# A change to a kernel

A Trainium2 kernel in raw Bass. Each change is traced through the code before it is run; then its result is given, and at the end why.

## The inputs

From the reference program:

~~~python
D_MODEL = 1024
BATCH = 1
SEQ = 128
DEPTH = 2
DEC_BATCH = 1
DEC_SEQ = 128
PAST_LEN = 128
GRID_W = 64
N_EVEN = (DEPTH + 1) // 2
N_ODD = DEPTH // 2
N_DIR = 2
HY_W = D_MODEL // 2
HY_ORDER = 2
HY_BANDS = 16
HY_EMB = 1 + 2 * HY_BANDS
HY_FF = 64
ML_W = D_MODEL // 2
ML_HEADS = 4
ML_HD = ML_W // ML_HEADS
ML_CHUNK = 64
EVEN_IN = 3 * HY_W + 4 * ML_W + N_DIR * 2 * ML_HEADS
ATT_HEADS = 16
ATT_HD = D_MODEL // ATT_HEADS
ATT_KV = 4
ATT_G = ATT_HEADS // ATT_KV
WINDOW = 128
QBLOCK = 128
ROPE_BASE = 10000.0
ODD_IN = (ATT_HEADS + 2 * ATT_KV) * ATT_HD
D_FF = 2816
N_EXPERTS = 8
TOP_K = 2
EPS = 1e-6
NEG = -1e30
kernel_name = "hyena_mlstm_swa_moe_diffusion_step"
~~~

The reference program's inputs, by name, type and shape:

~~~text
x_prompt: float32 [1, 128, 1024]
x_sample: float32 [1, 128, 1024]
state_C: float32 [1, 1, 2, 4, 128, 128]
state_n: float32 [1, 1, 2, 4, 128]
state_m: float32 [1, 1, 2, 4]
cache_k: float32 [1, 1, 4, 128, 64]
cache_v: float32 [1, 1, 4, 128, 64]
c: float32 [1, 1024]
c_ctx: float32 [1024]
norm1_g: float32 [2, 1024]
norm2_g: float32 [2, 1024]
w_ada: float32 [2, 1024, 6144]
b_ada: float32 [2, 6144]
ev_w_in: float32 [1, 1024, 3600]
ev_conv: float32 [1, 3, 1536]
hy_w1: float32 [1, 33, 64]
hy_b1: float32 [1, 64]
hy_w2: float32 [1, 64, 64]
hy_b2: float32 [1, 64]
hy_w3: float32 [1, 64, 2048]
hy_freq: float32 [1, 2, 64]
hy_d: float32 [1, 2, 512]
ml_b_gate: float32 [1, 2, 2, 4]
ml_norm_g: float32 [1, 4, 128]
ev_w_out: float32 [1, 1024, 1024]
ff_w1: float32 [1, 1024, 2816]
ff_w3: float32 [1, 1024, 2816]
ff_w2: float32 [1, 2816, 1024]
at_w_qkv: float32 [1, 1024, 1536]
at_q_g: float32 [1, 64]
at_k_g: float32 [1, 64]
at_sink: float32 [1, 16]
at_w_out: float32 [1, 1024, 1024]
moe_w_router: float32 [1, 1024, 8]
moe_b_router: float32 [1, 8]
moe_w1: float32 [1, 8, 1024, 2816]
moe_w3: float32 [1, 8, 1024, 2816]
moe_w2: float32 [1, 8, 2816, 1024]
~~~

## The kernel

This version passes the check below. Parts that the changes do not touch are left out, as marked.

~~~python
from contextlib import ExitStack
import concourse.bass as bass
import numpy as np
from concourse import mybir
ALU = mybir.AluOpType
ACT = mybir.ActivationFunctionType
F32 = mybir.dt.float32
F32R = mybir.dt.float32r
I32 = mybir.dt.int32
AX = mybir.AxisListType.X
P = 128
D = 1024
KD = D // P
G = 2
T = 128
HW = 512
NH = 4
HD = 128
NDIR = 2
# ... lines 20 to 36 left out
def _columns():
    at = 0
    for name, n in (("ident", P), ("prefix", P), ("mask", 2 * P), ("iota", 2 * P), ("shift", 2 * P),
# ... lines 40 to 46 left out
def constants():
# ... lines 48 to 52 left out
    put("ident", np.eye(P))
# ... lines 54 to 56 left out
    put("iota", np.broadcast_to(np.arange(2 * P)[None], (P, 2 * P)).copy())
    put("shift", np.stack([(i[:, None] == i[None, :] - 1), (i[:, None] == i[None, :] + 1)], 1).astype(float))
    n2 = 2 * T
# ... lines 60 to 62 left out
    sin_ny, cos_ny = sinm.copy(), cosm.copy()
# ... lines 64 to 79 left out
    t = np.linspace(0.0, 1.0, T, dtype=f32)[:, None]
    w = (2.0 * np.pi * np.arange(T, dtype=f32)[:, None] / T).astype(f32)
    bands = np.linspace(1e-4, 15, 16, dtype=f32)[None]
    z = np.concatenate([t, np.cos(bands * w), -np.sin(bands * w)], -1)
    put("zt", z.T)
# ... lines 85 to 92 left out
    put("tri", np.broadcast_to((j[None, :] < j[:, None]).astype(float)[None], (P, NE, NE)).copy())
# ... lines 94 to 97 left out
    for d in range(NDIR):
        for f in range(2):
            for g in range(G):
                for h in range(NH):
# ... lines 102 to 104 left out
def trunk(nc, a, o):
    with ExitStack() as ctx:
# ... lines 107 to 109 left out
        def sem(name):
            return ctx.enter_context(nc.semaphore(name))
        bank = [ctx.enter_context(nc.psum_tensor(f"bank{i}", [P, 512], F32)) for i in range(8)]
# ... lines 113 to 115 left out
        x_hi = sb("x_hi", [P, KD, G * T], F32R)
        x_lo = sb("x_lo", [P, KD, G * T], F32R)
# ... lines 118 to 135 left out
        cols = sb("cols", [P, 4, 64])
# ... lines 137 to 146 left out
        PselT = [sb(f"selT{i}", [P, G * T], F32R) for i in range(2)]
        sb("arena_1", [P, 6144 - 5120 - 2 * G * T])
# ... lines 149 to 158 left out
        ident = C("ident")
        modb = adac[:, 0:96].rearrange("p (l j) -> p l j", l=2)
        ngc = adac[:, 96:P].rearrange("p (n k) -> p n k", n=4)
        def ar(at, n):
            return arena[:, at:at + n]
        u = ar(0, 3072).rearrange("p (g n) -> p g n", g=G)
        convw = ar(3072, 4608).rearrange("p (w n) -> p w n", w=3)
        spec = ar(7680, 3072).rearrange("p (o i n) -> p o i n", o=2, i=3)
        vrow = ar(10752, 1024).rearrange("p (g n) -> p g n", g=G)
        sigo = ar(11776, 1024).rearrange("p (g n) -> p g n", g=G)
        qT = ar(12800, 1024).rearrange("p (h n) -> p h n", h=NH)
        kT = ar(13824, 1024).rearrange("p (h n) -> p h n", h=NH)
        hy1 = ar(14848, 2048).rearrange("p (i n) -> p i n", i=4)
        hyT = [Gb[:, :, :].rearrange("p g (i n) -> p (g i) n", i=2), hy1]
        taps = ar(10752, 2048).rearrange("p (i n) -> p i n", i=4)
        mags = ar(12800, 2048).rearrange("p (i n) -> p i n", i=4)
        hyhw3 = arena[0:64, 14848:16896]
        skip = Gb[0:1, 0, 0:1024]
        ada_rows = ar(7680, P)
        gcol = arena[0:16, 0:G * T]
        sinb = ar(0, 1024).rearrange("p (i n) -> p i n", i=8)
        rowq = hy1[0:ROWS, :, :].rearrange("p i n -> p (i n)").rearrange("p (i n) -> p i n", i=16)
        WT = ar(3072, 2048).rearrange("p (c n) -> p c n", c=16)
        ST = ar(5120, 2048).rearrange("p (c n) -> p c n", c=16)
# ... lines 183 to 189 stand in the diff
        rtmp = ar(13056, 1024).rearrange("p (i n) -> p i n", i=4)
        aqT = ar(5632, 2048).rearrange("p (j n) -> p j n", j=8)
        akT = [ar(c, 1024).rearrange("p (v n) -> p v n", v=KV) for c in (7680, 4096)]
        ckd = ar(8704, 512).rearrange("p (v d n) -> p v d n", v=KV, d=2)
        ckT = [ar(c, 512).rearrange("p (v n) -> p v n", v=KV) for c in (9216, 5120)]
        kd = ar(3072, 1024).rearrange("p (g v d n) -> p g v d n", g=G, v=KV, d=2)
        cv = ar(9728, 256)
        Pb = [ar(9984, 1536), ar(11520, 1536)]
        PTb = [ar(13056, 1536), ar(14592, 1536)]
        qkg = ar(16128, 128)
        sinkb = ar(16256, 16)
        Psel = [ar(4096 + 256 * i, 256).rearrange("p (g n) -> p g n", g=G) for i in range(2)]
        acc = ar(8192, 2048).rearrange("p (g n) -> p g n", g=G)
        sa = [ar(10240 + 256 * i, 256) for i in range(2)]
        grow = [ar(10752 + 256 * i, 256) for i in range(2)]
        tmpf = ar(11264, 1024).rearrange("p (i n) -> p i n", i=2)
        rw = ar(12288, 512)
        tmpr = ar(14848, 1024).rearrange("p (i n) -> p i n", i=2)
        slot = [sem(f"slot{i}_filled") for i in range(RAWX)]
        ld_c = sem("ld_cond")
        ld_k = sem("ld_constants")
        ld_x = sem("ld_x")
        ld_a = sem("ld_adaln")
        ac_mm = sem("adaln_constants_turned")
        ac_t = sem("adaln_constants_taken")
        ld_h = sem("ld_hyena")
        ld_h2 = sem("ld_hyena_skip")
        ld_g = sem("ld_gate_rows")
        ld_cw = sem("ld_conv")
        ld_n = sem("ld_states")
        ld_C = sem("ld_state_C")
        ld_mg = sem("ld_mlstm_gain")
        ld_at = sem("ld_attention")
        ld_r = sem("ld_router")
        pz = sem("pool_zeroed")
        dve = sem("dve_chain")
        act = sem("act_chain")
        stored = sem("outputs_stored")
        stored_st = sem("states_stored")
        stored_kv = sem("keys_values_stored")
        cond_ok = sem("cond_silu")
        ada_stg = sem("ada_rows_staged")
        ada_col = sem("ada_columns_made")
        modc_ok = sem("modc_ready")
        f_mm = sem("filter_products")
        f_arg = sem("filter_sine_args")
        f_sin = sem("filter_sines")
        f_tap = sem("filter_taps")
        f_abs = sem("filter_magnitudes")
        f_nrm = sem("filter_normalised")
        f_spec = sem("filter_spectra")
        f_spt = sem("filter_spectra_taken")
        n_rt = sem("norm_root")
# ... lines 243 to 259 left out
        kr_ok = sem("k_rows_turned")
        kw_ok = sem("k_weighted")
        wt_mm = sem("weight_logs")
        wt_ok = sem("weights_exp")
        st_ok = sem("scores_ready")
# ... lines 265 to 273 left out
        cv_ok = sem("conv_done")
# ... lines 275 to 292 left out
        sc_e = sem("probs_ready")
        sk_e = sem("sink_exp")
        pt_mm = sem("probs_turned")
        pt_t = sem("probs_turned_taken")
        pv_mm = sem("values_mixed")
# ... lines 298 to 360 left out
        def raw_slot(n, p=None):
# ... lines 362 to 369 left out
            place = raw[:, s, :] if s < RAW else ar(2048 * (s - RAW), 2048)
# ... lines 371 to 373 left out
        def high_of(eng, n, p=None):
# ... lines 375 to 379 left out
            nc.scalar.copy(w_hi[:, n % SPL, c], place[:, c]).then_inc(hi_ok, 1)
        def low_of(eng, n, p=None):
# ... lines 382 to 425 left out
        STATE_STORES = 16 * (NDIR + 2)
# ... lines 427 to 485 left out
        def _(pool):
            gp = nc.gpsimd
            gp.memset(cond_h0[:, :, G:2 * G].bitcast(F32), 0.0).then_inc(cond_s, 1)
            gp.dma_start(hyw1[:], a["hy_w1"][0]).then_inc(ld_h, 16)
            gp.dma_start(hyp[:, 0:64], a["hy_w2"][0]).then_inc(ld_h, 16)
            gp.dma_start(hyp[:, 64:65], a["hy_b1"].rearrange("a n -> n a")).then_inc(ld_h, 16)
            gp.dma_start(hyp[:, 65:66], a["hy_b2"].rearrange("a n -> n a")).then_inc(ld_h, 16)
            gp.dma_start(hyp[:, 66:68], a["hy_freq"][0].rearrange("a n -> n a")).then_inc(ld_h, 16)
            gp.dma_start(hyhw3, a["hy_w3"][0]).then_inc(ld_h, 16)
            gp.dma_start(ada_rows[0:96, :], a["b_ada"].rearrange("l (j p) -> (l j) p", p=P)).then_inc(ld_a, 16)
            gp.dma_start(ada_rows[96:112, :], a["norm1_g"].rearrange("l (k p) -> (l k) p", p=P)).then_inc(ld_a, 16)
            gp.dma_start(ada_rows[112:128, :], a["norm2_g"].rearrange("l (k p) -> (l k) p", p=P)).then_inc(ld_a, 16)
            gp.dma_start(skip, a["hy_d"].rearrange("a o n -> a (o n)")).then_inc(ld_h2, 16)
            gp.memset(ones[:], 1.0).then_inc(pz, 1)
            gp.memset(gb[:], 0.0).then_inc(pz, 1)
            gp.memset(m0[:], 0.0).then_inc(pz, 1)
            pool.wait_ge(pz, 3)
            for d in range(NDIR):
                for g in range(G):
                    r = 32 * d + 4 * g
                    gp.dma_start(gb[r:r + 4, :], a["ml_b_gate"][0, d].rearrange("f h -> h f")).then_inc(ld_g, 16)
                gp.dma_start(m0[32 * d + 4:32 * d + 8, :],
                             a["state_m"][0, 0, d].rearrange("(h a) -> h a", a=1)).then_inc(ld_g, 16)
                gp.dma_start(nst[:, 4 * d:4 * d + 4], a["state_n"][0, 0, d].rearrange("h n -> n h")
                             ).then_inc(ld_n, 16)
            gp.dma_start(msm[:, 0:64].rearrange("p (k n) -> p k n", k=KD),
                         a["moe_w_router"][0].rearrange("(k p) n -> p k n", p=P)).then_inc(ld_r, 16)
            gp.dma_start(msm[:, 64:72], a["moe_b_router"].to_broadcast([P, NE])).then_inc(ld_r, 16)
# ... lines 514 to 521 stand in the diff
            for odd in range(2):
                other = slice(0, 64) if odd else slice(64, 128)
                gp.memset(akT[odd][other], 0.0).then_inc(az, 1)
                gp.memset(ckT[odd][other], 0.0).then_inc(az, 1)
            for d in range(2):
                gp.dma_start(ckd[:, :, d, :], a["cache_k"][0, 0].rearrange("v s n -> s v n")).then_inc(ld_at, 16)
            gp.dma_start(cv.rearrange("p (v n) -> p v n", v=KV), a["cache_v"][0, 0].rearrange("v s n -> s v n")
                         ).then_inc(ld_at, 16)
            gp.dma_start(qkg[:, 0:64], a["at_q_g"].to_broadcast([P, AHD])).then_inc(ld_at, 16)
            gp.dma_start(qkg[:, 64:128], a["at_k_g"].to_broadcast([P, AHD])).then_inc(ld_at, 16)
            gp.dma_start(sinkb, a["at_sink"].to_broadcast([P, QH])).then_inc(ld_at, 16)
        @block.scalar
        def _(eng):
            sc = nc.scalar
            n_chain = [0]
            def link(ins):
                n_chain[0] += 1
                ins.then_inc(act, 1)
                eng.wait_ge(act, n_chain[0])
            eng.dma_start(condT[:, :, 0:1], a["c_ctx"].rearrange("(k p a) -> p k a", p=P, a=1)).then_inc(ld_c, 16)
# ... lines 542 to 544 left out
            sc.copy(cond_hl[:, :, 0:G], condT[:]).then_inc(cond_ok, 1)
            sc.copy(cond_h0[:, :, 0:G], condT[:]).then_inc(cond_s, 1)
            def high(n):
                high_of(eng, n)
            def stage_row(m):
# ... lines 550 to 552 left out
                sc.copy(stage[:, m % 2, :], ada_bank(m)[0:2 * G, :]).then_inc(ada_stg, 1)
# ... lines 554 to 575 left out
            def take_turned(s, norm):
                if norm is None:
                    for q in range(4):
                        g, h = q // 2, q % 2
                        eng.wait_ge(turned, 4 * s + q + 1)
                        sc.copy(x_hi[:, 4 * h:4 * h + 4, T * g:T * g + T],
# ... lines 582 to 586 left out
                for h in range(2):
                    eng.wait_ge(turned, 4 * s + h + 1)
                    for j in range(4):
                        k = 4 * h + j
                        ins = sc.activation(hF[:, k, 0:T], bank[4 + h][:, P * j:P * j + P], ACT.Identity,
                                            bias=modc[:, l, part, k, 0:1], scale=sca[:, norm, k, 0:1])
                    ins.then_inc(hT_a, 1)
                    if s < 5:
                        eng.wait_ge(hT_a, n + h + 1)
                        k4 = slice(4 * h, 4 * h + 4)
                        sc.copy(x_hi[:, k4, 0:T], hF[:, k4, 0:T]).then_inc(x_h, 1)
                if s < 5:
                    for h in range(2):
                        eng.wait_ge(hT_d, n + h + 1)
                        k4 = slice(4 * h, 4 * h + 4)
                        sc.copy(x_hi[:, k4, T:2 * T], hF[:, k4, T:2 * T]).then_inc(x_h, 1)
            def gate_rows_out(s):
                for q in range(4):
                    eng.wait_ge(gbm, 4 * s + q + 1)
                    sc.copy(Gb[:, q // 2, 512 * (q % 2):512 * (q % 2) + 512], bank[4 + q][:, :]).then_inc(gbt, 1)
# ... lines 607 to 615 left out
            def hidden_high(f, c):
                for g in range(f[0]):
                    b, _, turn = unit_at(f, c, g)
                    eng.wait_ge(h_t, n_unit(f, c, g))
                    sc.copy(g_hi[:, b, :], turn[:, 0:TW]).then_inc(gh_ok, 1)
# ... lines 621 to 636 left out
            for m in range(NB):
# ... lines 638 to 654 left out
                if m >= NB - 2:
                    for q in ((0, 1) if m == NB - 2 else (2, 3, 4, 5)):
                        eng.wait_ge(f_spec, q + 1)
                        sc.copy(spec[:, q // 3, q % 3, :], bank[4 + q % 2][:, :]).then_inc(f_spt, 1)
# ... lines 659 to 663 left out
            def take_gates(b):
                return sc.copy(gcol, b[0:16, 0:G * T])
            def two_heads(dst, i):
                return lambda b: sc.copy(dst[:, 2 * i:2 * i + 2, :], b[:, :].rearrange("p (h n) -> p h n", h=2))
# ... lines 668 to 672 left out
            def block_of(dst, c0):
                return lambda g, b: sc.copy(dst[:, g, c0:c0 + 512], b[:, :])
# ... lines 675 to 684 left out
            take_proj(3, two_heads(kT, 0))
            high(IN0 + 6)
            take_proj(4, two_heads(kT, 1))
# ... lines 688 to 692 left out
            for d in range(NDIR):
# ... lines 694 to 701 left out
            for q in range(4):
                eng.wait_ge(g_colt, 1)
                eng.wait_ge(cv_ok, 6)
                eng.wait_ge(wt_mm, q + 1)
                d, g = q // 2, q % 2
                for h in range(NH):
                    r = 32 * d + 4 * g + h
                    ins = sc.activation(WT[:, 4 * q + h, :], bank[4 + q % 2][:, P * h:P * h + P], ACT.Exp,
                                        bias=cols[:, 0, r:r + 1])
# ... lines 711 to 715 left out
            for d in range(NDIR):
                eng.wait_ge(cs_ok, d + 1)
                sc.copy(cout[:, d, :], bank[4 + d][:, :]).then_inc(cs_t, 1)
            sc.copy(sml[:, 240:248], bank[3][:, 288:296]).then_inc(cs_t, 1)
            eng.wait_ge(hs_q, 1)
            sc.activation(sml[:, 40:48], sml[:, 32:40], ACT.Sqrt, bias=C("eps"), scale=1.0 / HD).then_inc(hs_r, 1)
            eng.wait_ge(cs_t, 3)
            eng.dma_start(o["C"][0, 0].rearrange("d h i j -> i (d h) j"),
                          cout.rearrange("p d (h j) -> p (d h) j", h=NH)).then_inc(stored_st, 16)
# ... lines 725 to 745 left out
            def take_qkv(w):
                def take(g, b):
                    n = 512 if w < 2 else 256
                    sc.activation(sqs[:, g, 512 * w:512 * w + n], b[:, 0:n], ACT.Square)
                    return sc.copy(qkv[:, g, 512 * w:512 * w + 512], b[:, :])
                return take
            def take_queries(w):
                for g in range(G):
                    eng.wait_ge(at_t, 3 + 2 * w + g + 1)
                    sc.copy(aqT[:, 4 * w:4 * w + 4, T * g:T * g + T],
# ... lines 756 to 765 left out
                    gate_rows_out(2)
                    eng.wait_ge(tj_t, 17)
                    eng.dma_start(o["v"][0, 0].rearrange("v s n -> s v n"),
                                  qkv[:, 0, 1280:1536].rearrange("p (v n) -> p v n", v=KV)).then_inc(stored_kv, 16)
                if b == 1:
                    eng.wait_ge(q_ok, 1)
                    eng.dma_start(o["k"][0, 0].rearrange("v s n -> s v n"),
                                  qkv[:, 0, 1024:1280].rearrange("p (v n) -> p v n", v=KV)).then_inc(stored_kv, 16)
            take_queries(1)
            warm(ACT.Exp)
            for v in range(KV):
                b = 3 * (v % 2)
                eng.wait_ge(sc_m, v + 1)
                if v >= 2:
                    eng.wait_ge(pt_mm, 3 * (v - 1))
                for i in range(12):
                    part, h = i // 4, i % 4
                    at = 8 * v + 4 * (part > 0) + h
                    ins = sc.activation(Pb[v % 2][:, P * i:P * i + P], bank[b + part][:, P * h:P * h + P], ACT.Exp,
                                        bias=sml[:, 64 + at:65 + at], scale=AHD ** -0.5,
# ... lines 786 to 791 stand in the diff
            eng.wait_ge(stored_kv, 32)
            norm_root(3)
            high(MOE0 + 2)
            take_turned(5, 3)
            warm(ACT.Exp)
            for q in range(4):
                eng.wait_ge(hr_mm, q + 1)
                sc.copy(xn[:, q // 2, 512 * (q % 2):512 * (q % 2) + 512], bank[4 + q][:, :]).then_inc(hr_t, 1)
            eng.wait_ge(r_l, 1)
            sc.activation(rw[:, 16:32], rw[:, 16:32], ACT.Exp).then_inc(r_e, 1)
            warm(ACT.Silu)
            gate_rows_out(3)
            def gather(n0, par, p=None, step=0):
                for q in range(2):
                    eng.wait_ge(gj, plus(p, 3 * step, 3 * n0 + q + 1))
                    sc.copy(x_hi[:, 4 * q:4 * q + 4, T * par:T * par + T],
                            bank[2 + q][:, :].rearrange("p (k n) -> p k n", k=4)).then_inc(x_h, 1)
                eng.wait_ge(gj, plus(p, 3 * step, 3 * n0 + 3))
                sc.copy(PselT[par][:], bank[7][:, 0:G * T]).then_inc(gj_t, 1)
            def experts(r):
# ... lines 812 to 815 left out
                with eng.Fori(0, NE // XB) as p:
                    for i in range(XB):
# ... lines 818 to 827 left out
                        sc.copy(y_hi[:, 0:512], bank[4][:, :])
                        sc.copy(y_hi[:, 512:D], bank[5][:, :]).then_inc(y_a, 1)
# ... lines 830 to 843 left out
        def _(eng):
# ... lines 845 to 850 left out
            def bc(ap, n):
                return ap.unsqueeze(len(ap.shape)).to_broadcast([*ap.shape, n])
            link(v_.memset(mlx[:], 0.0))
            def low(n0, n1=None):
                for n in range(n0, n0 + 1 if n1 is None else n1):
                    low_of(eng, n)
# ... lines 857 to 870 left out
            low(0, 9)
            eng.wait_ge(ac_mm, 1)
            v_.tensor_copy(adac[:], bank[3][:, 3 * P:4 * P]).then_inc(ac_t, 1)
            low(9, 12)
            eng.wait_ge(ld_h, 16 * 6)
            for n in range(2):
                eng.wait_ge(f_mm, n + 1)
                if n:
                    eng.wait_ge(f_sin, n)
                link(v_.tensor_scalar(sinb[0:64, 0, :], bank[3][0:64, P * n:P * n + P], hyp[:, 64 + n:65 + n],
                                      hyp[:, 66 + n:67 + n], ALU.add, ALU.mult))
                range_reduce(n)
                low(12 + 3 * n, 15 + 3 * n)
            eng.wait_ge(f_mm, 3)
            for q in range(4):
                ins = v_.tensor_tensor(taps[:, q, :], bank[4 + q][:, :], C("decay"), ALU.mult)
            ins.then_inc(f_tap, 1)
            link(v_.memset(rowq[:, 4:8, :], 0.0))
            low(18, 21)
            eng.wait_ge(ld_h2, 16)
            for r in range(2):
                if r:
# ... lines 893 to 898 stand in the diff
                v_.tensor_tensor(taps[0:1, 2 * r, :], taps[0:1, 2 * r, :], skip[:, 512 * r:512 * r + 512], ALU.add
                                 ).then_inc(f_nrm, 1)
            def mod_columns(l):
                eng.wait_ge(ada_col, NB * (l + 1))
                link(v_.tensor_tensor(modc[:, l].rearrange("p a k g -> p (a k) g"),
                                      bank[2][:, P * l:P * l + 96].rearrange("p (m g) -> p m g", g=G),
                                      bc(modb[:, l, :], G), ALU.add))
                for i in range(2):
                    ins = v_.scalar_tensor_tensor(sca[:, l + 2 * i], modc[:, l, 1 + 3 * i], 1.0,
                                                  bc(ngc[:, l + 2 * i, :], G), ALU.add, ALU.mult)
                ins.then_inc(modc_ok, 1)
            def norm_rows(i):
                for g in range(G):
                    c = slice(2 * i + g, 2 * i + g + 1)
                    eng.wait_ge(n_rt, 2 * i + g + 1)
                    link(v_.reciprocal(rstd[:, c], rt[:, c]))
                    v_.tensor_scalar(xn[:, g, :], x[:, g, :], rstd[:, c], None, ALU.mult).then_inc(rows_ok, 1)
            def take_turned(s, norm):
                if norm is None:
                    for q in range(4):
                        g, h = q // 2, q % 2
                        part = slice(4 * h, 4 * h + 4), slice(T * g, T * g + T)
# ... lines 921 to 925 left out
                for h in range(2):
# ... lines 927 to 929 left out
                    for j in range(4):
                        k = 4 * h + j
                        ins = v_.tensor_scalar(hF[:, k, T:2 * T], bank[6 + h][:, P * j:P * j + P],
                                               sca[:, norm, k, 1:2], modc[:, l, part, k, 1:2], ALU.mult, ALU.add)
                    ins.then_inc(hT_d, 1)
                    if s < 5:
                        for g, hh in (((0, 0),) if h == 0 else ((1, 0), (0, 1), (1, 1))):
                            k4, c = slice(4 * hh, 4 * hh + 4), slice(T * g, T * g + T)
                            eng.wait_ge(x_h, inputs_split(s) - 3 + 2 * g + hh)
                            v_.tensor_tensor(x_lo[:, k4, c], hF[:, k4, c], x_hi[:, k4, c].bitcast(F32), ALU.subtract
                                             ).then_inc(x_l, 1)
                if s < 5:
                    eng.wait_ge(x_l, inputs_split(s))
            def gate_source(s):
                l, part = s // 2, 2 + 3 * (s % 2)
                for g in range(G):
                    ins = v_.tensor_copy(Gb[:, g, :].rearrange("p (k n) -> p k n", k=KD),
                                         bc(modc[:, l, part, :, g], P))
                ins.then_inc(gbs, 1)
            def add_projection(n0, s):
                eng.wait_ge(gbt, 4 * (s + 1))
                w0 = WOUT if s == 0 else AOUT
                low(w0 + 3, w0 + 5)
                for i in range(4):
                    n, g, c = n0 + i, i % 2, slice(512 * (i // 2), 512 * (i // 2) + 512)
                    eng.wait_ge(used, w0 + 2 * (i // 2) + 2)
                    link(v_.tensor_tensor(tmpr[:, g, :], out_bank(n)[:, :], Gb[:, g, c], ALU.mult))
# ... lines 957 to 968 stand in the diff
                               ).then_inc(sel_ok, 1)
            eng.wait_ge(ld_g, 16 * 6)
# ... lines 971 to 977 stand in the diff
            v_.tensor_tensor_scan(rowq[fwd, 4, :], ones[fwd, :], rowq[fwd, 2, :], 0.0, ALU.mult, ALU.add)
            link(v_.tensor_tensor_scan(rowq[bwd, 4, ::-1], ones[bwd, :], rowq[bwd, 2, ::-1], 0.0, ALU.mult, ALU.add))
            link(v_.tensor_tensor(rowq[:, 5, :], rowq[:, 0, :], rowq[:, 4, :], ALU.subtract))
            v_.tensor_tensor_scan(rowq[fwd, 6, :], ones[fwd, :], rowq[fwd, 5, :], m0[fwd, 0:1], ALU.mult, ALU.max)
            link(v_.tensor_tensor_scan(rowq[bwd, 6, ::-1], ones[bwd, :], rowq[bwd, 5, ::-1], m0[bwd, 0:1],
                                       ALU.mult, ALU.max))
            link(v_.tensor_tensor(rowq[:, 7, :], rowq[:, 4, :], rowq[:, 6, :], ALU.add))
            v_.tensor_copy(mlx[fwd, 0:1], rowq[fwd, 7, P - 1:P])
            v_.tensor_copy(mlx[bwd, 0:1], rowq[bwd, 7, 0:1])
            v_.tensor_scalar(mlx[fwd, 1:2], rowq[fwd, 6, P - 1:P], -1.0, None, ALU.mult)
            v_.tensor_scalar(mlx[bwd, 1:2], rowq[bwd, 6, 0:1], -1.0, None, ALU.mult)
            v_.tensor_scalar(rowq[:, 8, :], rowq[:, 6, :], -1.0, None, ALU.mult).then_inc(g_mu, 1)
            low(29, 36)
            eng.wait_ge(g_col, 1)
            v_.tensor_copy(cols[:, :, 0:ROWS], bank[3][:, 0:256].rearrange("p (i n) -> p i n", i=4)[:, :, 0:ROWS]
                           ).then_inc(g_colt, 1)
            eng.wait_ge(ld_cw, 16)
            def conv_taps(c):
                w, g = c // 2, c % 2
# ... lines 997 to 1006 left out
            def conv_sum(c):
# ... lines 1008 to 1010 left out
                v_.tensor_tensor(uc, uc, bank[1][:, :], ALU.add).then_inc(cv_ok, 1)
            low(36, 38)
            for c in range(6):
                conv_taps(c)
                if c == 1:
                    low(38, 42)
                if c:
                    conv_sum(c - 1)
                    low(41 + c)
            conv_sum(5)
            low(47)
            for q in range(4):
                g = q % 2
                eng.wait_ge(wt_ok, q + 1)
                eng.wait_ge(qk_ok, 2)
                v_.scalar_tensor_tensor(ST[:, 4 * q:4 * q + 4, :],
                                        bank[6 + g][:, :].rearrange("p (h n) -> p h n", h=NH), HD ** -0.5,
                                        WT[:, 4 * q:4 * q + 4, :], ALU.mult, ALU.mult).then_inc(st_ok, 1)
                if g:
                    low(48 + q // 2)
            den, rd, tiny = sml[:, 0:4], sml[:, 4:8], sml[:, 8:12]
            def heads(ap):
                return ap.rearrange("p (h n) -> p h n", h=NH)
            T0, T1 = heads(hyT[0][:, 0, :]), heads(hyT[0][:, 1, :])
# ... lines 1035 to 1040 stand in the diff
                if g:
                    link(v_.tensor_tensor(tiny, bank[1][:, 272 + 4 * d:276 + 4 * d], w_inter, ALU.mult))
                    link(v_.tensor_tensor(den, pden, tiny, ALU.add))
                    pden = den
                link(v_.scalar_tensor_tensor(tiny, pden, -1.0, floor, ALU.mult, ALU.max))
                link(v_.tensor_tensor(den, pden, tiny, ALU.max))
                link(v_.reciprocal(rd, den))
                num = heads(bank[4 + q % 2][:, :])
                hs = heads(xn[:, g, HW:2 * HW])
                dst = T1 if d else hs
                if g:
                    link(v_.tensor_tensor(T0, heads(bank[6 + d][:, :]), bc(w_inter, HD), ALU.mult))
                    link(v_.tensor_tensor(T0, T0, num, ALU.add))
                    link(v_.tensor_tensor(dst, T0, bc(rd, HD), ALU.mult))
                else:
                    link(v_.tensor_tensor(dst, num, bc(rd, HD), ALU.mult))
                eng.sem_inc(nu_t, 1)
# ... lines 1058 to 1068 stand in the diff
            v_.tensor_reduce(sml[:, 32:40], sq.rearrange("p g (h n) -> p (g h) n", h=NH), AX, ALU.add
                             ).then_inc(hs_q, 1)
            eng.wait_ge(ld_mg, 16)
            link(v_.tensor_tensor(sigo, sigo, mgain.unsqueeze(1).to_broadcast([P, G, HW]), ALU.mult))
            link(v_.tensor_tensor(hall, hall, sigo, ALU.mult))
            eng.wait_ge(hs_r, 1)
            link(v_.reciprocal(sml[:, 48:56], sml[:, 40:48]))
            for g in range(G):
                hg = heads(xn[:, g, HW:2 * HW])
                link(v_.tensor_tensor(hg, hg, bc(sml[:, 48 + 4 * g:52 + 4 * g], HD), ALU.mult))
            eng.wait_ge(cs_ok, 2)
            for r in range(2):
                A, B, Dd = spec[:, r, 0, :], spec[:, r, 1, :], spec[:, r, 2, :]
                for g in range(G):
                    n = 2 * r + g
                    eng.wait_ge(fz_mm, n + 1)
                    if n >= 2:
                        eng.wait_ge(iz_mm, n - 1)
                    Pz, Qz, t_ = bank[4 + 2 * g], bank[5 + 2 * g], hyT[g]
                    v_.tensor_tensor(t_[:, 0, :], Pz[:, :], A, ALU.mult)
# ... lines 1089 to 1093 left out
                    low(54 + 6 * r + g)
                for g in range(G):
# ... lines 1096 to 1099 left out
                    low(56 + 6 * r + 2 * g, 58 + 6 * r + 2 * g)
# ... lines 1101 to 1134 left out
            low(FF0 + 2)
# ... lines 1136 to 1139 left out
            low(QKV0)
# ... lines 1141 to 1153 left out
            low(QKV0 + 1)
            take_turned(3, 1)
            low(QKV0 + 2)
            gate_source(2)
            stats = sml[:, 0:48].rearrange("p (g n) -> p g n", g=G)
            for b, w in enumerate(QKV_BLOCKS):
                nh = 8 if w < 2 else KV
                c = slice(8 * w, 8 * w + nh)
                if b < 2:
                    low(QKV0 + 3 + 2 * b)
                if b == 0:
                    low(QKV0 + 4)
# ... lines 1166 to 1175 left out
                for g in range(G):
                    qk = qkv[:, g, 512 * w:512 * w + AHD * nh].rearrange("p (h n) -> p h n", n=AHD)
                    link(v_.tensor_tensor(qk, qk, bc(stats[:, g, c], AHD), ALU.mult))
# ... lines 1179 to 1197 left out
                if b == 1:
                    for q in range(3):
                        eng.wait_ge(at_t, q + 1)
                        for odd in range(2):
                            part = slice(64 * odd, 64 * odd + 64)
                            src = bank[3 + 2 * q][part, :].rearrange("p (v n) -> p v n", v=KV)
                            dst = akT[odd][part, :, T * q:T * q + T] if q < 2 else ckT[odd][part]
                            ins = v_.tensor_copy(dst, src)
                        ins.then_inc(at_td, 1)
            def maxima(v):
                b = 3 * (v % 2)
                eng.wait_ge(sc_mm, v + 1)
                mx = sml[:, 208:220]
                for part in range(3):
                    ins = v_.tensor_reduce(mx[:, 4 * part:4 * part + 4],
                                           bank[b + part][:, :].rearrange("p (h n) -> p h n", h=4), AX, ALU.max)
                link(ins)
                link(v_.tensor_tensor(mx[:, 4:8], mx[:, 4:8], mx[:, 8:12], ALU.max))
                s4 = sinkb[:, 4 * v:4 * v + 4].unsqueeze(1).to_broadcast([P, 2, 4])
                m8 = mx[:, 0:8].rearrange("p (g h) -> p g h", g=2)
                neg = sml[:, 64 + 8 * v:72 + 8 * v]
                link(v_.scalar_tensor_tensor(m8, m8, AHD ** -0.5, s4, ALU.mult, ALU.max))
                link(v_.tensor_scalar(neg, mx[:, 0:8], -1.0, None, ALU.mult))
                link(v_.tensor_tensor(sml[:, 176 + 8 * v:184 + 8 * v].rearrange("p (g h) -> p g h", g=2),
                                      neg.rearrange("p (g h) -> p g h", g=2), s4, ALU.add))
# ... lines 1223 to 1234 stand in the diff
                link(v_.reciprocal(sk, sk))
                eng.wait_ge(pv_mm, v + 1)
                for g in range(G):
                    ins = v_.tensor_tensor(xn[:, g, TW * v:TW * v + TW].rearrange("p (h n) -> p h n", h=4),
                                           bank[b][:, TW * g:TW * g + TW].rearrange("p (h n) -> p h n", h=4),
                                           bc(sk[:, 4 * g:4 * g + 4], AHD), ALU.mult)
                ins.then_inc(pv_t, 1)
            maxima(0)
            for v in range(KV):
                if v + 1 < KV:
                    maxima(v + 1)
                values(v)
                if v < 3:
                    low(AOUT + v)
            eng.wait_ge(pv_t, KV)
            for g in range(G):
                eng.sem_inc(rows_ok, 1)
            take_turned(4, None)
            add_projection(4, 2)
            norm_rows(3)
            low(MOE0 + 2)
# ... lines 1256 to 1270 left out
            v_.tensor_tensor(E, L, bc(top, NE), ALU.subtract).then_inc(r_l, 1)
# ... lines 1272 to 1289 left out
            link(v_.tensor_tensor(gates[:, :, 1:9], E, bc(dsum, NE), ALU.mult))
# ... lines 1291 to 1308 left out
            def gather(n0, par, p=None, step=0):
                for q in range(2):
                    eng.wait_ge(x_h, plus(p, 2 * step, X0 + 2 * n0 + q + 1))
                    dst = slice(4 * q, 4 * q + 4), slice(T * par, T * par + T)
# ... lines 1313 to 1368 left out
        def _(eng):
            pe = nc.tensor
            def mm(out, lhsT, rhs, start, stop):
                return pe.matmul(out, lhsT, rhs, start=start, stop=stop)
# ... lines 1373 to 1402 left out
            for i in range(2 * NB):
# ... lines 1404 to 1408 left out
                if i == 6:
                    eng.wait_ge(ld_a, 48)
                    pe.transpose(bank[3][:, 3 * P:4 * P], ada_rows, ident).then_inc(ac_mm, 1)
# ... lines 1412 to 1439 left out
            def turn_rows(s):
                for q in range(4):
# ... lines 1442 to 1444 left out
                    for j in range(4):
                        c = 512 * half + P * j
                        ins = pe.transpose(bank[4 + q][:, P * j:P * j + P], xn[:, g, c:c + P], ident)
# ... lines 1448 to 1451 left out
            def proj(t, n, width):
# ... lines 1453 to 1463 left out
                else:
                    w_h, w_l = (t_[:, n % SPL, 0:KD * width].rearrange("p (k n) -> p k n", k=KD) for t_ in (w_hi, w_lo))
                    for k in range(KD):
                        ins = split3(b[0:width, 0:G * T], x_hi[:, k, :], x_lo[:, k, :], w_h[:, k, :], w_l[:, k, :],
                                     False, k == 0, k == KD - 1)
                ins.then_inc(used, 1)
            def proj_pair(s, n, banks, ready):
                for i in range(2):
# ... lines 1472 to 1474 left out
                    for g in range(G):
                        if i == 0:
                            ready(g)
                        for kk in range(HALFK):
                            k, c = HALFK * i + kk, slice(T * g, T * g + T)
# ... lines 1480 to 1492 left out
            for f in range(2):
                for g in range(G):
                    c = ROWS * (G * f + g)
                    ins = mm(bank[4][0:ROWS, P * f:P * f + P], C("spread", 16)[:, c:c + ROWS],
                             gcol[:, T * g:T * g + T], g == 0, g == 1)
# ... lines 1498 to 1502 left out
            for g in range(G):
                for h in range(NH):
                    ins = mm(bank[6 + g][:, P * h:P * h + P], kT[:, h, T * g:T * g + T], qT[:, h, T * g:T * g + T],
# ... lines 1506 to 1509 left out
            for i, r in enumerate((5, 9, 10, 11)):
                ins = mm(bank[3][:, 64 * i:64 * i + ROWS], rowq[:, r, :], ident[0:ROWS, 0:ROWS], True, True)
# ... lines 1512 to 1522 left out
            for c in range(6):
                eng.wait_ge(cw_ok, c + 1)
                if c:
                    eng.wait_ge(cv_ok, c)
                for i in range(2):
                    ins = mm(bank[1][:, :], C("shift")[:, P * i:P * i + P], hyT[0][:, 2 * (c % 2) + i, :],
                             i == 0, i == 1)
                ins.then_inc(cv_mm, 1)
                fill(24 + c)
            eng.wait_ge(sel_ok, 2)
            eng.wait_ge(g_mu, 1)
            for q in range(4):
                if q >= 2:
                    eng.wait_ge(wt_ok, q - 1)
                d, g = q // 2, q % 2
                for h in range(NH):
                    out = bank[4 + q % 2][:, P * h:P * h + P]
                    mm(out, selr[:, 8 * d + 4 * g + h, :], rowq[:, 8, :], True, False)
                    ins = mm(out, ident, C("mask")[:, P * d:P * d + P], False, True)
                ins.then_inc(wt_mm, 1)
# ... lines 1543 to 1570 stand in the diff
                    mm(bank[4 + d][:, P * h:P * h + P], k_, vrow[:, 0, P * h:P * h + P], True, True)
                    ins = mm(bank[3][:, 288 + 4 * d + h:289 + 4 * d + h], k_, ones[:, 0:1], True, True)
                ins.then_inc(cs_ok, 1)
            eng.wait_ge(cs_t, 3)
            for r in range(2):
                for g in range(G):
                    if r:
                        eng.wait_ge(iz_ok, g + 1)
                    mm(bank[4 + 2 * g][:, :], C("fc"), u[:, g, 0:HW], True, True)
                    mm(bank[5 + 2 * g][:, :], C("fsn"), u[:, g, 0:HW], True, True).then_inc(fz_mm, 1)
                    fill(36 + 6 * r + g)
                for g in range(G):
                    eng.wait_ge(fz_ok, 2 * r + g + 1)
                    mm(bank[1 + 2 * g][:, :], C("ic"), hyT[g][:, 0, :], True, False)
                    mm(bank[1 + 2 * g][:, :], C("is"), hyT[g][:, 2, :], False, True).then_inc(iz_mm, 1)
                    fill(38 + 6 * r + 2 * g)
                    fill(39 + 6 * r + 2 * g)
            ada_cols(2 * NB - 1)
            turn_rows(1)
            def gate_rows(s):
                eng.wait_ge(gbs, s + 1)
                for q in range(4):
                    for j in range(4):
                        c = 512 * (q % 2) + P * j
                        ins = mm(bank[4 + q][:, P * j:P * j + P], Gb[:, q // 2, c:c + P], ident, True, True)
# ... lines 1596 to 1608 left out
            def wide(f, c, i):
# ... lines 1610 to 1615 left out
                for g in range(f[0]):
# ... lines 1617 to 1620 left out
                    for kk in range(HALFK):
                        k = HALFK * i + kk
                        xh, xl = (t[:, k, T * at:T * at + T] for t in (x_hi, x_lo))
# ... lines 1624 to 1627 left out
            def turn_hidden(f, c):
                for g in range(f[0]):
                    b, _, turn = unit_at(f, c, g)
                    eng.wait_ge(h_g, n_unit(f, c, g))
                    for j in range(2):
                        ins = pe.transpose(turn[:, P * j:P * j + P], grow[b][:, P * j:P * j + P], ident)
# ... lines 1634 to 1671 left out
            for b in range(3):
# ... lines 1673 to 1675 left out
                if b == 1:
# ... lines 1677 to 1679 left out
                    for q in range(3):
                        for v in range(KV):
                            src = (kd[:, q, v] if q < 2 else ckd[:, v]).rearrange("p d n -> p (d n)")
                            ins = pe.transpose(bank[3 + 2 * q][:, P * v:P * v + P], src, ident)
                        ins.then_inc(at_t, 1)
            def turn_queries(w):
                eng.wait_ge(q_ok, w + 2)
                for g in range(G):
                    for j in range(4):
                        c = 512 * w + P * j
                        ins = pe.transpose(bank[4 + 2 * g + w][:, P * j:P * j + P], qkv[:, g, c:c + P], ident)
                    ins.then_inc(at_t, 1)
            def scores(v):
                b = 3 * (v % 2)
                if v >= 2:
                    eng.wait_ge(pv_t, v - 1)
                    eng.wait_ge(sc_e, v - 1)
                for part, g in enumerate((0, 1, 1)):
                    for i in range(4):
                        h = 4 * v + i
                        keys = ckT[h % 2][:, v, :] if part == 1 else akT[h % 2][:, v, T * g:T * g + T]
                        ins = mm(bank[b + part][:, P * i:P * i + P], aqT[:, h // 2, T * g:T * g + T], keys, True, True)
# ... lines 1702 to 1710 left out
            for v in range(KV):
# ... lines 1712 to 1714 left out
                eng.wait_ge(sc_e, v + 1)
                for q in range(3):
                    n = 3 * v + q
                    if n >= 2:
                        eng.wait_ge(pt_t, n - 1)
                    for j in range(4):
                        i = 4 * q + j
                        ins = pe.transpose(bank[6 + n % 2][:, P * j:P * j + P], Pb[v % 2][:, P * i:P * i + P], ident)
                    ins.then_inc(pt_mm, 1)
                eng.wait_ge(pt_t, 3 * v + 3)
                for h in range(4):
                    own = slice(1280 + AHD * v, 1280 + AHD * v + AHD)
                    PT = [PTb[v % 2][:, P * (4 * q + h):P * (4 * q + h) + P] for q in range(3)]
# ... lines 1728 to 1731 left out
                ins.then_inc(pv_mm, 1)
# ... lines 1733 to 1740 left out
            for g in range(G):
                for k in range(KD):
                    ins = mm(bank[0][:, NE * g:NE * g + NE], hF[:, k, T * g:T * g + T], msm[:, NE * k:NE * k + NE],
                             k == 0, k == KD - 1)
            ins.then_inc(r_mm, 1)
            for q in range(4):
                g = q // 2
                for j in range(4):
                    k = 4 * (q % 2) + j
                    ins = pe.transpose(bank[4 + q][:, P * j:P * j + P], hF[:, k, T * g:T * g + T], ident)
# ... lines 1751 to 1760 left out
            def gather(n0, par, p=None, step=0):
# ... lines 1762 to 1771 left out
                for g in range(G):
                    ins = pe.transpose(bank[7][:, T * g:T * g + T], Psel[par][:, g, :], ident)
                ins.then_inc(gj, 1)
            def combine(n0, p, step, r, par, h):
# ... lines 1776 to 1782 left out
                for i in range(2):
                    sel_, c = PselT[par][:, T * h:T * h + T], slice(512 * i, 512 * i + 512)
# ... lines 1785 to 1816 left out
_INS = ["x_prompt", "x_sample", "state_C", "state_n", "state_m", "cache_k", "cache_v", "c", "c_ctx",
# ... lines 1818 to 1820 left out
_OUTS = [("y_prompt", (1, T, D)), ("y_sample", (1, T, D)), ("C", (1, 1, NDIR, NH, HD, HD)), ("n", (1, 1, NDIR, NH, HD)),
         ("m", (1, 1, NDIR, NH)), ("k", (1, 1, KV, T, AHD)), ("v", (1, 1, KV, T, AHD))]
# ... lines 1823 to 1826 left out
    arrays, ins, outs = {}, {}, {}
# ... lines 1828 to 1830 left out
        ins[name] = nc.dram_tensor(f"in_{name}", arr.shape, mybir.dt.from_np(arr.dtype), kind="ExternalInput").ap()
# ... lines 1832 to 1836 left out
~~~

## The check

Each version is built for the chip and then run in the instruction-level simulator with its race detector on. The run must end, and the outputs must be finite and agree with the reference within bounds. A version can fail by a data race, a semaphore race, a deadlock, NaN or inf, wrong values, a read of memory that it has not written, or a refusal by the build. The simulator fills memory that was never written with NaN and refuses most reads of bytes that still belong to an earlier tile.

## Change 1, to the kernel above

~~~diff
--- before.py
+++ after.py
@@ -183,7 +183,7 @@
         selr = xn[0:ROWS, :, :].rearrange("p g n -> p (g n)").rearrange("p (c n) -> p c n", c=16)
         kw = hy1[:, 0:2, :].rearrange("p i n -> p (i n)").rearrange("p (d h n) -> p d h n", d=NDIR, h=NH)
         cout = ar(13824, 1024).rearrange("p (d n) -> p d n", d=NDIR)
-        stateC = ar(3072, 1024).rearrange("p (d h n) -> p d h n", d=NDIR, h=NH)
+        stateC = [ar(c, 512).rearrange("p (h n) -> p h n", h=NH) for c in (7168, 3072)]
         mgain = ar(4096, 512)
         qkv = ar(0, 3072).rearrange("p (g n) -> p g n", g=G)
         sqs = ar(9984, 2560).rearrange("p (g n) -> p g n", g=G)
@@ -514,8 +514,12 @@
             pool.wait_ge(used, 20)
             gp.dma_start(convw, a["ev_conv"][0].rearrange("(a w) n -> a w n", a=1).to_broadcast([P, 3, 3 * HW])
                          ).then_inc(ld_cw, 16)
-            pool.wait_ge(st_ok, 4)
-            gp.dma_start(stateC.rearrange("p d h n -> p (d h) n"), a["state_C"][0, 0].rearrange("d h i j -> i (d h) j")).then_inc(ld_C, 16)
+            for d in range(NDIR):
+                if d == 0:
+                    pool.wait_ge(cv_ok, 6)
+                else:
+                    pool.wait_ge(st_ok, 4)
+                gp.dma_start(stateC[d], a["state_C"][0, 0, d].rearrange("h i j -> i h j")).then_inc(ld_C, 16)
             gp.dma_start(mgain, a["ml_norm_g"].rearrange("a h n -> a (h n)").to_broadcast([P, HW])
                          ).then_inc(ld_mg, 16)
             pool.wait_ge(resid, 2)
@@ -786,6 +790,12 @@
                                         accum_out=sml[:, 96 + 12 * v + i:97 + 12 * v + i])
                 sc.activation(sml[:, 144 + 8 * v:152 + 8 * v], sml[:, 176 + 8 * v:184 + 8 * v], ACT.Exp
                               ).then_inc(sc_e, 1)
+                for q in range(3):
+                    n = 3 * v + q
+                    eng.wait_ge(pt_mm, n + 1)
+                    if v >= 2 and q == 0:
+                        eng.wait_ge(pv_mm, v - 1)
+                    sc.copy(PTb[v % 2][:, 512 * q:512 * q + 512], bank[6 + n % 2][:, :]).then_inc(pt_t, 1)
             take_turned(4, None)
             for n in range(AOUT + 3, AOUT + 6):
                 high(n)
@@ -893,6 +903,8 @@
                     low(21)
                 eng.wait_ge(f_mm, 4 + r)
                 link(v_.reciprocal(Gb[:, 1, 512 * r:512 * r + 512], bank[6 + r][:, :]))
+                if r:
+                    low(22)
                 for d in range(NDIR):
                     link(v_.tensor_tensor(taps[:, 2 * r + d, :], taps[:, 2 * r + d, :],
                                           Gb[:, 1, 512 * r:512 * r + 512], ALU.mult))
@@ -957,12 +969,12 @@
                     v_.tensor_tensor(x[:, g, c], x[:, g, c], tmpr[:, g, :], ALU.add).then_inc(ro_t, 1)
                     if i == 1:
                         low(w0 + 5)
-            low(22, 24)
+            low(23)
             norm_rows(0)
             mod_columns(0)
             low(24)
             take_turned(0, 0)
-            low(25, 27)
+            low(25, 28)
             eng.wait_ge(turned, 4)
             for d in range(NDIR):
                 v_.tensor_copy(selr[:, 8 * d:8 * d + 8, :], bc(ident[0:ROWS, 32 * d:32 * d + 8], P)
@@ -971,7 +983,7 @@
             eng.wait_ge(g_rows, 1)
             v_.tensor_scalar(rowq[:, 0, :], bank[4][0:ROWS, 0:P], gb[:, 0:1], None, ALU.add)
             v_.tensor_scalar(rowq[:, 1, :], bank[4][0:ROWS, P:2 * P], gb[:, 1:2], None, ALU.add).then_inc(g_in, 1)
-            low(27, 29)
+            low(28)
             eng.wait_ge(g_f, 1)
             link(v_.scalar_tensor_tensor(rowq[:, 2, :], rowq[:, 1, :], 0.0, rowq[:, 8, :], ALU.min, ALU.subtract))
             fwd, bwd = slice(0, 8), slice(32, 40)
@@ -1035,6 +1047,12 @@
             for q in range(4):
                 d, g = q // 2, q % 2
                 r = 32 * d + 4 * g
+                if q == 3:
+                    eng.wait_ge(kr_ok, 1)
+                    for d in range(NDIR):
+                        ins = v_.scalar_tensor_tensor(kw[:, d], heads(bank[6][:, :]), HD ** -0.5,
+                                                      bc(cols[:, 3, 32 * d:32 * d + 4], HD), ALU.mult, ALU.mult)
+                    ins.then_inc(kw_ok, 1)
                 w_inter, floor = cols[:, 1, r:r + 4], cols[:, 2, r:r + 4]
                 eng.wait_ge(nu_ok, q + 1)
                 pden = bank[1 if g else 3][:, 256 + 4 * q:260 + 4 * q]
@@ -1058,11 +1076,6 @@
                 if d:
                     link(v_.tensor_tensor(hs, hs, T1, ALU.add))
                 low(50 + q)
-            eng.wait_ge(kr_ok, 1)
-            for d in range(NDIR):
-                ins = v_.scalar_tensor_tensor(kw[:, d], heads(bank[6][:, :]), HD ** -0.5,
-                                              bc(cols[:, 3, 32 * d:32 * d + 4], HD), ALU.mult, ALU.mult)
-            ins.then_inc(kw_ok, 1)
             hall = xn[:, :, HW:2 * HW]
             sq = hyT[0][:, 0:2, :]
             link(v_.tensor_tensor(sq, hall, hall, ALU.mult))
@@ -1223,12 +1236,7 @@
                 eng.sem_inc(sc_m, 1)
             def values(v):
                 b = 3 * (v % 2)
-                for q in range(3):
-                    n = 3 * v + q
-                    eng.wait_ge(pt_mm, n + 1)
-                    if v >= 2 and q == 0:
-                        eng.wait_ge(pv_mm, v - 1)
-                    v_.tensor_copy(PTb[v % 2][:, 512 * q:512 * q + 512], bank[6 + n % 2][:, :]).then_inc(pt_t, 1)
+                eng.wait_ge(sc_e, v + 1)
                 sums, sk = sml[:, 96 + 12 * v:108 + 12 * v], sml[:, 144 + 8 * v:152 + 8 * v]
                 link(v_.tensor_tensor(sk, sk, sums[:, 0:8], ALU.add))
                 link(v_.tensor_tensor(sk[:, 4:8], sk[:, 4:8], sums[:, 8:12], ALU.add))
@@ -1543,28 +1551,30 @@
                 if q % 2:
                     fill(30 + q // 2)
             eng.wait_ge(ld_n, 32)
-            eng.wait_ge(ld_C, 16)
             for q in range(4):
                 d, g = q // 2, q % 2
+                if g:
+                    eng.wait_ge(ld_C, 16 * (d + 1))
                 eng.wait_ge(st_ok, 4)
                 if q >= 2:
                     eng.wait_ge(nu_t, q - 1)
+                if q == 3:
+                    for h in range(NH):
+                        ins = pe.transpose(bank[6][:, P * h:P * h + P], kT[:, h, 0:T], ident)
+                    ins.then_inc(kr_ok, 1)
                 for h in range(NH):
                     s_, v = ST[:, 4 * q + h, :], vrow[:, g, P * h:P * h + P]
                     mm(bank[4 + q % 2][:, P * h:P * h + P], s_, v, True, True)
                     ins = mm(bank[1 if g else 3][:, 256 + 4 * q + h:257 + 4 * q + h], s_, ones[:, 0:1], True, True)
                     if g:
                         qt = qT[:, h, T:2 * T]
-                        mm(bank[6 + d][:, P * h:P * h + P], qt, stateC[:, d, h, :], True, True)
+                        mm(bank[6 + d][:, P * h:P * h + P], qt, stateC[d][:, h, :], True, True)
                         ins = mm(bank[1][:, 272 + 4 * d + h:273 + 4 * d + h], qt, nst[:, 4 * d + h:4 * d + h + 1],
                                  True, True)
                 ins.then_inc(nu_ok, 1)
                 fill(32 + q)
+            eng.wait_ge(kw_ok, 1)
             eng.wait_ge(nu_t, 4)
-            for h in range(NH):
-                ins = pe.transpose(bank[6][:, P * h:P * h + P], kT[:, h, 0:T], ident)
-            ins.then_inc(kr_ok, 1)
-            eng.wait_ge(kw_ok, 1)
             for d in range(NDIR):
                 for h in range(NH):
                     k_ = kw[:, d, h, :]
~~~

### Trace

1. The hunks, in order.
 - `stateC` changes from one 1024-column view at 3072 to two 512-column views: `stateC[0]` at arena 7168, `stateC[1]` at 3072.
 - Pool: one state DMA becomes two, both incrementing `ld_C` by 16. The first follows `cv_ok >= 6`, the second `st_ok >= 4`.
 - ScalarE: gains the `PTb` copies out of banks 6 and 7, with `pt_mm`, `pv_mm` and `pt_t`.
 - VectorE: `low(22)` moves earlier, `low(22, 24)` becomes `low(23)`, `low(25, 27)` becomes `low(25, 28)`, and `low(27, 29)` becomes `low(28)`.
 - VectorE: the `kw` product moves to the top of trip q == 3 (`kr_ok`, `kw_ok`, bank 6).
 - VectorE: `values` loses the copies and gains a wait on `sc_e`.
 - TensorE: waits on `ld_C` per direction; the `kT` transposes into bank 6 move to q == 3; the order of the `kw_ok` and `nu_t` waits changes.

2. Space for `stateC`. `convw` is 3072..7680, `WT` 3072..5120, `ST` 5120..7168, and `spec` starts at 7680. `stateC[0]` is 7168..7680: the tail of `convw`, outside `WT`, `ST` and `spec`. Is `convw` still being read? `conv_sum(5)` ends with `.then_inc(cv_ok, 1)`, the sixth increment, and follows the last `conv_taps` on VectorE. The pool's wait for 6 covers it. `stateC[1]` is 3072..3584, inside `WT[0:4]`. Its reader is the first `ST` product, covered by `st_ok >= 4`. `mgain`, at 4096, still follows that same wait. Both placements hold. The per-direction source `h i j -> i h j` gives `[128, 4, 128]`, equal to the view.

3. The `PTb` copies on ScalarE. It may read PSUM and write SBUF, and the data are fp32. For v = 0 it does the exponentials, `sc_e` becomes 1, and it waits for `pt_mm` 1, 2, 3 while copying to columns 0, 512 and 1024 from banks 6, 7, 6. TensorE transposes after `sc_e >= v + 1` and, for n >= 2, after `pt_t >= n - 1`, so n = 2 waits for the copy n = 0. Middle trip v = 2: n = 6, 7, 8, and overwriting `PTb[0]` waits for `pv_mm >= 1`, the matmuls of v = 0. Last, v = 3: `pv_mm >= 2`, with `pt_t` ending at 12.

4. Can those copies close a cycle? ScalarE at v needs `sc_m >= v + 1`, from `maxima(v)`, which VectorE runs before `values(v - 1)`. `scores(v)` for v >= 2 needs `pv_t >= v - 1` and `sc_e >= v - 1`. For v = 2 that is `values(0)` and the exponentials of trip 0. `values(0)` needs `sc_e` 1 and `pv_mm` 1, the latter of which in turn needs ScalarE's three copies of trip 0; these need no score later than `scores(1)`. The printed waits form no cycle. The removed `pt_mm` wait in `values` is replaced by `sc_e >= v + 1` for the accumulated sums, and bank reads still follow `pv_mm`. `rtmp` at 13056 overlaps `PTb[0]`, but VectorE's use of it precedes `sc_m`, which precedes the exponentials.

5. The moved `low` calls. Indices remain 21, 22, 23, 24, 25..27, 28, 29: each once, in order. Whether the earlier positions of 22 and 27 wait on something VectorE itself has yet to supply depends on `low_of`, ScalarE's `high` order and `proj`, which are left out. No failure is shown there.

6. The `kw` move. TensorE at q = 3 waits for `nu_t >= 2`. VectorE increments it after the linked instructions of q = 1, so its read of bank 6 (`bank[6 + d]`, d = 0) is over. The transposes fill bank 6, `kr_ok` becomes 1, and TensorE goes on to banks 5, 1 and 7. VectorE, having finished q = 2, reads bank 6 in a different bank from those writes. It then increments `kw_ok` and waits for `nu_ok` 4, which TensorE reaches without `kw_ok`. No cycle. `kw` covers 14848..15872; `T0` and `T1` lie in `Gb`, so it clears them. The inner loop rebinds `d`, leaving 1, and for q = 3 `d` was already 1; `r` was computed before. The later cache matmuls wait for both `kw_ok` and `nu_t >= 4`, so banks 4 and 5 are free.

7. Now `ld_C`, by value. The pool issues DMA 0 after `cv_ok >= 6`, then waits for `st_ok >= 4` and issues DMA 1. Nothing on the pool waits for `ld_C`. DMA 0 raises the total by 16, DMA 1 by 16 more. TensorE at q = 1 runs `eng.wait_ge(ld_C, 16 * (d + 1))` with d = 0, hence `>= 16`; at q = 3 it is `>= 32`. For 32 every increment is needed, so that wait is exact.

8. Is 16 met by DMA 0 alone? Is DMA 1 perhaps issued only after the q = 1 wait has passed? Its gate is `st_ok >= 4`, which VectorE raises with no dependence on TensorE passing q = 1. TensorE needs that same `st_ok` value for q = 0. By the time TensorE reaches the q = 1 wait, DMA 1 may already be in flight. Does anything force DMA 0 to be complete before DMA 1 starts? Neither `st_ok` nor the conv chain depends on `ld_C`; the gates order issue only.

9. The Trainium skill's DMA page states that each engine of a transfer posts its own +1, that DMAs through one queue are not ordered in completion, and that two DMAs in flight sharing one semaphore can satisfy the first's threshold before it has fully landed. Here, say, 12 increments from DMA 0 and 4 from DMA 1 meet 16. TensorE then reads `stateC[0][:, h, :]` at 7168 while part of it is still being written. The loads seen in the passing lines on `ld_h` (96), `ld_a` (48), `ld_g` (96) and `ld_n` (32) wait for the full total, so they lack this ambiguity. The old `ld_C` had one DMA and a wait for 16.

10. Weighing. Placement, attention copies and the `kw` move close on printed lines; the `low` moves cannot be fully traced. The `ld_C >= 16` wait can be met by different sets of increments from two unordered DMAs, whatever the usual timing. A data race on `stateC[0]` is its consequence, while the semaphore ambiguity is the cause and is expected to be reported first. With DMA 0 issued well ahead, values would usually be right, so a pass is possible only if the detector treats the two pool DMAs as ordered. The forecast is a semaphore race.

Verdict before the run: it fails with a semaphore race (chance of passing: 15 in 100).

### Result

The version failed with a semaphore race.

~~~text
SemaphoreRace: PE (I-10595) waits for semaphore $117 ld_state_C >= 16, which can be met by Pool (I-3131) (incremented it to 16) and also by Pool (I-3133) (incremented it to 32): on hardware the wait may pass after either.
~~~

## Trying a fix

Step 9 found it: PE I-10595 is the q = 1 wait for `ld_C` at 16, and Pool I-3131 and I-3133 are the two `stateC` DMAs. The repair must order the second's increments after the first's sixteen; a pool wait before that DMA does so.

~~~diff
--- before.py
+++ after.py
@@ -520,4 +520,5 @@
                 else:
                     pool.wait_ge(st_ok, 4)
+                    pool.wait_ge(ld_C, 16)
                 gp.dma_start(stateC[d], a["state_C"][0, 0, d].rearrange("h i j -> i h j")).then_inc(ld_C, 16)
             gp.dma_start(mgain, a["ml_norm_g"].rearrange("a h n -> a (h n)").to_broadcast([P, HW])
~~~

Only the first DMA can now bring `ld_C` to 16, because the second is issued after that count is complete; the wait for 32 still needs both. The first DMA hangs on `cv_ok` alone, so the new pool wait closes no cycle. No space or total changes. The remaining risk is a fault hidden behind this one, in the moved `low` calls or in the ScalarE copies, whose surroundings are partly left out. Chance of passing: 86 in 100.

The patched version passed the check.

The pass confirms that one pool wait on `ld_C` before the second state load removes the race; the patched version was not run on a chip. It cures the fault. It gives up the overlap of the two state loads, and the second load and the pool's later work queue behind the first. The forecast's "hangs on `cv_ok` alone" is too narrow: `pool.wait_ge(used, 20)` also stands before the first load. The try's "must order the second's increments after the first's sixteen" is too strict. Ordering them after TensorE's wait for 16 would also remove the race. So would a semaphore of its own for each load, with TensorE waiting for 16 on each, and that would keep the overlap.

## Why change 1 failed

For a wait for at least a count of DMA increments, an increment that it did not count is safe only if it is ordered after the wait or after the increments that the wait counted. The gates `cv_ok` and `st_ok` order issue and give neither. Before the change, `ld_C` had one load and one wait for its full 16, so there was no other increment to count. The Trainium skill's DMA page reports stale partitions on trn2 from two loads in flight on one semaphore, so a chip could be harmed too: `mm(bank[6 + d]..., qt, stateC[d]...)` could read partly old bytes. This kernel on a chip is not run.

The trace in hindsight. The forecast of a semaphore race was right. Steps 7 to 9 decided it and hold. The recounts agree: `ld_h` 96 from six loads, `ld_a` 48 from three, `ld_g` 96 from six, `ld_n` 32 from two. Step 5 rests on left-out lines of `low_of`, `high_of` and `proj`. Step 4's remark that the use of `rtmp` precedes `sc_m` rests on left-out users, and step 2's on the partly omitted `conv_taps`. The patched version keeps those placements, the copies, the `low` moves and the `kw` move, and passes, which settles these doubts for the simulator.

To carry over. When one DMA with one full-count wait is split into several DMAs on the same semaphore, check each wait below the total: if a later DMA can be in flight then and is not ordered after the increments that the wait counts, its increments can meet that wait before the earlier data has landed.
